# A change to a kernel

A Trainium2 kernel in raw Bass. Each change is traced through the code before it is run; then its result is given, and at the end why.

## The inputs

From the reference program:

~~~python
D_MODEL = 2048
BATCH = 1
SEQ = 256
DEPTH = 2
N_A_LAYERS = DEPTH // 2
N_B_LAYERS = DEPTH - N_A_LAYERS
SSM_WIDTH = D_MODEL // 2
SSM_GROUP = 16
SSM_GROUPS = SSM_WIDTH // SSM_GROUP
SSM_STATE = 64
DT_MIN = 0.001
DT_MAX = 0.1
N_HEADS = 16
HEAD_DIM = 128
N_KV_HEADS = 4
HEADS_PER_KV = N_HEADS // N_KV_HEADS
ATTN_WIDTH = N_HEADS * HEAD_DIM
KV_WIDTH = N_KV_HEADS * HEAD_DIM
N_BRANCH = 3
CMP_BLOCK = 32
CMP_STRIDE = 16
SEL_BLOCK = 64
N_SELECT = 16
WINDOW = 512
Q_BLOCK = 64
B_IN_WIDTH = ATTN_WIDTH * (1 + N_BRANCH) + N_BRANCH * N_HEADS
LN_EPS = 1e-5
DEEPNORM_ALPHA = (2 * DEPTH) ** 0.25
DEEPNORM_BETA = (8 * DEPTH) ** -0.25
MASK_VALUE = -1e30
FORCE_SCORE = 1e6
DEPTH_2 = 1
EPS = 1e-6
CHUNK = 64
A_HEADS = 8
A_DK = 128
A_DV = 128
A_WIDTH = A_HEADS * A_DV
B_QK_HEADS = 4
B_V_HEADS = 8
B_DK = 128
B_DV = 128
B_WIDTH = B_V_HEADS * B_DV
CONV = 4
B_CONV_CH = 2 * B_QK_HEADS * B_DK + B_WIDTH
MIX_WIDTH = A_WIDTH + B_WIDTH
P_HEADS = 8
N_KEYS = 128
P_DKEY = 256
def setup_inputs(seed=0):
    out = dict(first_inputs(seed))
    for name, value in second_inputs(seed + 1).items():
        if name != "x":
            out[name + "_2"] = value
    return out
def setup_inputs(seed=0):
    import zlib
    import numpy as np
    out = dict(_drawn_inputs(seed))
    spreads = {}
    factors = {'a_lam_re': 64.0,
     'a_lam_im': 29.016,
     'a_log_dt': 31.488,
     'a_b_re': 34.808,
     'a_b_im': 36.864,
     'a_c_re': 34.184,
     'a_c_im': 34.304,
     'a_b_glu': 61.037,
     'cmp_pos_k': 64.0,
     'cmp_pos_v': 8.0,
     'hgrn_norm_g_2': 57.886,
     'gdn_norm_g_2': 58.392,
     'final_norm_g_2': 24.596,
     'ffn_norm_g_2': 19.873}
    for name, (base, spread) in spreads.items():
        noise = np.random.default_rng([zlib.crc32(name.encode()), seed]).standard_normal(out[name].shape)
        drawn = base * np.exp(spread * noise) if base else spread * noise
        out[name] = jnp.asarray(drawn.astype(out[name].dtype))
    for name, factor in factors.items():
        out[name] = (out[name] * factor).astype(out[name].dtype)
    return out
~~~

## The kernel

This version passes the check below. Parts that the changes do not touch are left out, as marked.

~~~python
import itertools
from contextlib import ExitStack
import numpy as np
import concourse.bass as bass
from concourse import mybir
F32 = mybir.dt.float32
F32R = mybir.dt.float32r
BF16 = mybir.dt.bfloat16
U32 = mybir.dt.uint32
ALU = mybir.AluOpType
ACT = mybir.ActivationFunctionType
AX = mybir.AxisListType
P = 128
T = 256
TT = T // P
# ... lines 16 to 21 left out
BANKS = 3
BANK = 512
# ... lines 24 to 28 left out
NCMP, CSTRIDE, CBLOCK = (T - 32) // 16 + 1, 16, 32
# ... lines 30 to 37 left out
BVH, BQH = 8, 4
# ... lines 39 to 79 left out
    def __call__(self, ins, sem=None):
        sem = self.own if sem is None else sem
# ... lines 82 to 85 left out
class Kernel:
    def __init__(self, nc, ctx, ins, out):
        self.nc, self.ctx, self.ins, self.out, self.part = nc, ctx, ins, out, []
        self.mem = ctx.enter_context(nc.sbuf_tensor("mem", [P, MEM], F32))
        self.rounded = ctx.enter_context(nc.sbuf_tensor("rounded", [P, ROUNDED], F32R))
        self.ps = ctx.enter_context(nc.psum_tensor("ps", [P, 8, BANK], F32))
# ... lines 92 to 95 left out
        self.bank_free = self.sem("bank_free")
# ... lines 97 to 103 left out
    def sem(self, name):
        handle = self.nc.alloc_semaphore(name)
        self.part.append(handle)
        return handle
# ... lines 108 to 131 left out
    def stream(self, sp, upto, ahead=RAW):
        upto = min(PIECES * upto + ahead, PIECES * AT_EXPERTS + RAW)
        while self.issued < upto:
# ... lines 135 to 138 left out
            src = self.ins[name]
# ... lines 140 to 148 left out
            else:
                if i >= RAW:
                    sp.wait_ge(self.low_done, i - RAW + 1)
                sp.dma_start(self.raw(i % RAW), src[i + shift]).then_inc(self.landed[i % RAW], 16)
# ... lines 153 to 174 left out
        for n, (i, half, kk) in enumerate(KINDS[part % 2]):
# ... lines 176 to 187 left out
    def piece(self, pe, c, act, kind):
        t, part = divmod(c, PIECES)
        if part == 0:
            pe.wait_ge(self.bank_free, t + 1)
        pe.wait_ge(self.low_done, c + 1)
        self.piece_products(c, part, t % BANKS, act, kind).then_inc(self.multiplied, 1)
    def multiply(self, pe, first, n, act, kind, ready=None):
        def body(t, j, g):
            bank = (first + j) % BANKS
            pe.wait_ge(self.bank_free, g * BANKS + (first + j + 1))
# ... lines 198 to 204 left out
    def split_and_drain(self, eng, first, n, split, emit=None):
# ... lines 206 to 208 left out
        def drain(t, j, g):
            if emit:
                eng.wait_ge(self.multiplied, g * PIECES * BANKS + PIECES * (first + j + 1))
                emit((first + j) % BANKS, t).then_inc(self.bank_free, 1)
# ... lines 213 to 219 left out
        for tt in range(TT):
# ... lines 221 to 227 left out
        tt, c = divmod(b, 4)
# ... lines 229 to 231 left out
    def copy_turned(self, act, dst, full, high, tile):
        for b in range(8):
            act.wait_ge(full, b + 1)
            self.nc.scalar.copy(self.turned_bank(dst[0], b), self.bank(b, tile)).then_inc(high, 1)
# ... lines 236 to 240 left out
        for tt in range(TT):
# ... lines 242 to 253 left out
class Residual:
    def __init__(self, k, first, n, act, x, scale, dst, stats, loads):
        self.k, self.first, self.n, self.act, self.x, self.scale, self.dst = k, first, n, act, x, scale, dst
# ... lines 257 to 261 left out
    def drained(self, j):
        return self.first + j + 1 + BANKS
    def fetch(self, sp, upto):
        for i, (to, name, layer) in enumerate(self.loads):
            self.k.stream(sp, self.first + 2 + 2 * i, ahead=0)
            src = self.k.ins[name]
            sp.dma_start(to, src if layer is None else src[layer]).then_inc(self.rows_in, 16)
# ... lines 269 to 281 left out
    def high(self, act):
        k, n = self.k, self.n
        a = k.stepper(act, k.astep)
        def squares(j):
            act.wait_ge(k.bank_free, self.drained(j))
# ... lines 287 to 300 left out
    def low(self, dve):
# ... lines 302 to 305 left out
        for j in range(n + 1):
# ... lines 307 to 309 left out
            if j:
                t = self.first + j - 1
                dve.wait_ge(k.multiplied, PIECES * (t + 1))
                k.nc.vector.scalar_tensor_tensor(
                    out=rows(self.dst, j - 1), in0=rows(self.x, j - 1), scalar=self.scale,
                    in1=k.ps[:, t % BANKS, :].rearrange("p (a n) -> p a n", a=TT), op0=ALU.mult,
                    op1=ALU.add).then_inc(k.bank_free, 1)
                if self.scale != 1.0:
                    dve.wait_ge(k.bank_free, self.drained(j - 1))
# ... lines 319 to 324 left out
STEP = 4
# ... lines 326 to 331 left out
def s5_mixer(k):
    nc, ps, ins = k.nc, k.ps, k.ins
# ... lines 334 to 357 left out
    rows, dst = k.at(8192, 4096), k.at(12288, 4096)
# ... lines 359 to 362 left out
    half = lambda a, h: a[:, 1024 * h:1024 * h + 1024]
    x_in = [k.sem(f"x_landed_{n}") for n in range(PIECES)]
    x_high, x_low = k.sem("x_high"), k.sem("x_low")
    loaded, consts, bc_in, skip_in = (k.sem(n) for n in "s5_params consts_landed s5_matrices s5_channels".split())
# ... lines 367 to 374 left out
    powers, turned, b_copied, c_powers = (k.sem(n) for n in "b_powers b_turned b_copied c_powers".split())
# ... lines 376 to 382 left out
    S_BANK, Y_BANK = (4, 0), (4, 6)
# ... lines 384 to 387 left out
    with nc.Block() as block:
# ... lines 389 to 401 left out
        def _(act):
# ... lines 403 to 422 left out
            def make_dense(out, src, sem):
# ... lines 424 to 451 left out
            for t in range(N_A_IN):
# ... lines 453 to 458 left out
                dst, src = uz[:, t * BANK:(t + 1) * BANK], ps[:, t % BANKS, :]
                if t < N_A_IN // 2:
                    dst = dst.rearrange("p (b l n) -> p b l n", b=2, l=STEP)
                    src = src.rearrange("p (b n l) -> p b l n", b=2, l=STEP)
                nc.scalar.copy(dst, src).then_inc(k.bank_free, 1)
# ... lines 464 to 472 left out
            nc.scalar.copy(mz[:, :, 0:1], zero.unsqueeze(1).to_broadcast([P, 32, 1])).then_inc(decay_wide, 1)
# ... lines 474 to 479 left out
            for h in range(2):
                for s in range(4):
                    rows = slice(32 * s, 32 * s + 32)
                    dst = mats[h].rearrange("p (n c) -> p n c", c=P)[rows, :, 32 * s:32 * s + 32]
                    src = ps[rows, 2 + h, :].rearrange("p (n c) -> p n c", c=32)
                    nc.scalar.copy(dst, src).then_inc(m_copied, 1)
# ... lines 486 to 496 left out
            for h in range(2):
                act.wait_ge(y_sum, 2 * h + 2)
                for n in range(2):
                    j = 4 * h + 2 * n
                    dst = gel[:, j * T:(j + 2) * T].rearrange("p (b n l) -> p b l n", b=2, l=STEP)
                    src = ps[:, Y_BANK[h] + n, :].rearrange("p (b l n) -> p b l n", b=2, l=STEP)
                    nc.scalar.activation(dst, src, ACT.Gelu_apprx_tanh).then_inc(gelu_done, 1)
# ... lines 504 to 507 left out
            for n in range(N_GLU):
# ... lines 509 to 511 left out
                for sub in range(4):
# ... lines 513 to 516 left out
                    last.then_inc(k.bank_free if sub == 3 else sig_done, 1)
# ... lines 518 to 523 left out
        def _(pe):
            def turn(l):
                src = (bb, b2)[min(l, 1)]
# ... lines 527 to 584 left out
            def gated_pieces(first, n, parts, low, glu):
                for t in range(first, first + n):
                    pe.wait_ge(k.bank_free, t + 1)
# ... lines 588 to 612 left out
            pe.wait_ge(k.bank_free, AT_A_IN + 6 + BANKS)
            kernels()
            pe.wait_ge(k.bank_free, AT_A_IN + N_A_IN + BANKS)
# ... lines 616 to 630 left out
        def _(dve):
# ... lines 632 to 635 left out
            tt, ts_, stt = nc.vector.tensor_tensor, nc.vector.tensor_scalar, nc.vector.scalar_tensor_tensor
# ... lines 637 to 797 left out
            for h in range(2):
                dve.wait_ge(sig_done, 3 * h + 3)
                dve.wait_ge(k.bank_free, AT_GLU + h + 1 + BANKS)
# ... lines 801 to 805 left out
            for n in range(N_A_OUT):
# ... lines 807 to 810 left out
                for tt_ in range(TT):
# ... lines 812 to 816 left out
                    else:
                        last.then_inc(k.bank_free, 1)
                dve.wait_ge(k.bank_free, t + 1 + BANKS)
# ... lines 820 to 826 left out
ATT_SRC, GATE_LOW, ATT_OUT, OUTS = ATT + 1024, ATT + 4992, ATT + 3776, 7
# ... lines 828 to 836 left out
    for tt in range(TT):
# ... lines 838 to 843 left out
def attention(k):
    nc, ps = k.nc, k.ps
# ... lines 846 to 856 left out
    src = [k.at(ATT_SRC + CBLOCK * n_cmp * i, CBLOCK * n_cmp) for i in range(2)]
# ... lines 858 to 868 left out
    w_in, w_high, w_low, g_sum, g_done = (k.sem("gate_" + n) for n in "weights w_high w_low sum done".split())
    k_in, v_in, small_in, src_ready, hid_sum, hid_out, out_sum, c_out = (k.sem("cmp_" + n) for n in (
        "k_weights v_weights small_weights raised hidden_sum hidden_gelu sum copied").split())
    (masks, c_scores, c_raised, c_exp, c_norm, s_ready, m_ready, e_ready, turned, c_turned, pt_ready, ct_ready, o_ready,
     o_read, z_ready, y_ready, full, split) = (k.sem("att_" + n) for n in (
# ... lines 874 to 876 left out
    var, root, normed, h_full, h_high, h_low = (k.sem("ln1_" + n) for n in "var root rows turned high low".split())
    def drained(s):
        return AT_KV + s + 1 + BANKS
# ... lines 880 to 882 left out
        tt, h = STEPS[i]
# ... lines 884 to 894 left out
    with nc.Block() as block:
# ... lines 896 to 905 left out
        def _(pe):
            at = [0]
            def upto(p):
                for n in range(at[0], min(p, n_pieces)):
                    if n < PIECES:
                        pe.wait_ge(h_low, TT * (n + 1))
                    k.piece(pe, first + n, hT, kind(n))
                at[0] = max(at[0], p)
# ... lines 914 to 984 left out
            for j in range(HEADS // 2):
                upto(AT_CSCORES + PIECES * j)
                pe.wait_ge(c_out, 2)
                pe.wait_ge(k.bank_free, drained(N_KV + j))
# ... lines 989 to 1025 left out
        def _(act):
            a = k.stepper(act, k.astep)
            at = [0]
            def drain(s):
# ... lines 1030 to 1035 left out
                nc.scalar.copy(k.at(to, BANK), ps[:, (AT_KV + s) % BANKS, :]).then_inc(k.bank_free, 1)
            def upto(p):
                for n in range(at[0], min(p + HIGH_AHEAD, n_pieces)):
                    k.high(act, first + n)
                    if n >= PIECES + HIGH_AHEAD and (n - HIGH_AHEAD) % PIECES == 0:
                        drain((n - HIGH_AHEAD) // PIECES - 1)
                at[0] = max(at[0], min(p + HIGH_AHEAD, n_pieces))
# ... lines 1043 to 1070 left out
            def silu(m, b0, b1):
                act.wait_ge(k.bank_free, drained(N_KV + 8 + 3 * m + b1 - 1))
# ... lines 1073 to 1080 left out
            for p in range(1, AT_STEP[0]):
                upto(p)
                if p in AT_W1:
                    i, c = w1_parts[AT_W1.index(p)]
# ... lines 1085 to 1099 left out
            for p in range(AT_STEP[0], n_pieces + 1):
# ... lines 1101 to 1106 left out
                if p - 2 in AT_STEP:
                    exps(AT_STEP.index(p - 2))
                if p - 4 in AT_STEP:
                    copy(AT_STEP.index(p - 4))
                if p - 8 in AT_STEP:
                    scale(AT_STEP.index(p - 8))
                if p in AT_Z:
                    silu(AT_Z.index(p), 0, 3)
# ... lines 1115 to 1117 left out
            def y_high(j):
                act.wait_ge(full, j + 1)
                act.wait_ge(k.multiplied, first + n_pieces - 3 + j // 2)
                nc.scalar.copy(mh[:, j * BANK:(j + 1) * BANK], ps[:, Y_BANKS[j], :]).then_inc(split, 1)
# ... lines 1122 to 1130 left out
        def _(dve):
# ... lines 1132 to 1134 left out
            def upto(p):
                for n in range(at[0], min(p + LOW_AHEAD, n_pieces)):
                    k.low(dve, first + n)
                at[0] = max(at[0], min(p + LOW_AHEAD, n_pieces))
            def raise_source(i):
                dve.wait_ge(small_in, 64)
                dve.wait_ge(k.bank_free, drained(2 * i + 1))
                tiles = kv[:, 2 * i * BANK:(2 * i + 2) * BANK].rearrange("p (h t) -> p h t", t=T)
                places = src[i].rearrange("p (l h b) -> p l h b", l=CBLOCK, h=KVH)
                for h in range(KVH):
                    for half in range(2):
                        ls = slice(16 * half, 16 * half + 16)
                        blocks = tiles[:, h, 16 * half:16 * half + CSTRIDE * NCMP].rearrange("p (b l) -> p l b", l=CSTRIDE)
                        ins = tt_(places[:, ls, h, :], blocks,
                                  pos[i][:, ls].unsqueeze(2).to_broadcast([P, CSTRIDE, NCMP]), ALU.add)
                ins.then_inc(src_ready, 1)
            def raise_scores(tt):
# ... lines 1152 to 1154 left out
                v(tt_(c3, ps[:, 6 + tt, 0:240].rearrange("p (h n) -> p h n", n=NCMP),
                      cadd[:, tt * 16:tt * 16 + 15].unsqueeze(1).to_broadcast([P, HEADS, NCMP]), ALU.add))
                v(nc.vector.tensor_reduce(mx, c3, AX.X, ALU.max))
                v(tt_(c3, c3, mx.unsqueeze(2).to_broadcast([P, HEADS, NCMP]), ALU.subtract), c_raised)
            def normalise(tt):
# ... lines 1160 to 1162 left out
                v(tt_(c3, c3, cmul[:, tt * 16:tt * 16 + 15].unsqueeze(1).to_broadcast([P, HEADS, NCMP]), ALU.mult))
# ... lines 1164 to 1231 left out
            for p in range(AT_STEP[0] + 2, n_pieces):
                upto(p)
                if p - 2 in AT_STEP:
                    maxes(AT_STEP.index(p - 2))
                if p == AT_STEP[0] + 3:
                    normalise(1)
                if p - 5 in AT_STEP:
                    copy(AT_STEP.index(p - 5))
                if p in AT_GATED:
                    i = AT_GATED.index(p)
# ... lines 1242 to 1246 left out
            def y_low(j):
                dve.wait_ge(split, j + 1)
# ... lines 1249 to 1260 left out
    s5_mixer(k)
    attention(k)
BDK = 128
MIX_LOW, H3 = 32768, 34816
FFN_G, FFN_ST, FIN_SQ = 4096, 6144, 6656
H2, MIX = 0, 4096
AF, AQ, AI = 8192, 10240, 12288
PRB, QKV, TOK = 14336, 18432, 22528
CM, UM, TM, QM = 14336, 16384, 18432, 20480
NM, AM, QKT = 26624, 28672, 30720
MASKS, GDN_SMALL, BA, W_BETA, BETA_LOW = 32768, 34176, 34752, 34784, 35040
HG_LG, HG_TRI, GAINS, NORM_ST, HG_FAC, SQ = 35168, 35232, 35264, 35520, 35680, 35744
XN_LOW = 36896
KA, EN, ZB, ZA, HB, KTOK, HG_ST, HG_ATT, RESET, QA = (14336, 16384, 18432, 20480, 22528, 24576, 26624, 28672, 30720, 32768)
TRIU, TRIU_S, TRIL, TRIL_S, LEVELS = 0, P, 2 * P, 3 * P, 4 * P
# ... lines 1276 to 1282 stand in the diff
AT_MIX = PIECES * N_IN2 - 2
def second_mixers(k):
    nc, ps = k.nc, k.ps
    xT = k.split_x(XN_LOW)
    pre, h2, xn = k.at(18432, 4096), k.at(H2, 4096), k.at(8192, 4096)
    moments = k.at(LN2_ST + 96, 32)
    row_sums, msq, rms_roots, rms_rs = (moments[:, 16 + 2 * i:18 + 2 * i] for i in range(4))
    ln_var, ln_root, h2_ready, rows_summed, msq_ready, rms_root, normed_x, x_full, x_high, x_low = (k.sem("ln2_" + n) for n in (
        "var root rows sums means rms_root rms_rows turned high low").split())
    first, n_pieces = PIECES * AT_IN2, PIECES * N_IN2
    w, ba, parts = k.at(W_BETA, KC * 16), k.at(BA, 32), k.split_small(BETA_LOW, KC * 16)
    src, qkv, tok, cw = k.at(PRB, 4096), k.at(QKV, 4096), k.at(TOK, 4096), k.at(GDN_SMALL, 64)
    qkt, xt, nm, am = k.at(QKT, 2048), k.at(QKT, 2048), k.at(NM, 2048), k.at(AM, 2048)
    cm, um, tm, qm = k.at(CM, 2048), k.at(UM, 2048), k.at(TM, 2048), [k.at(QM, 1024), k.at(SQ, 1024)]
    sm = k.at(GDN_SMALL + 64, 512)
    rows = sm[:, 0:16]
    small = {name: sm[:, 16 + 16 * i:32 + 16 * i] for i, name in enumerate(
        "beta x relu low ex g gc ekd egc bg ss rs root na".split())}
    masks = k.at(MASKS, 11 * P)
    levels = masks[:, LEVELS:]
    kd, vn, state, r, oq = qm[0], qm[1], k.at(CM, 1024), k.at(CM + 1024, 1024), k.at(NM, 1024)
# ... lines 1304 to 1307 left out
    half = lambda a, f: a[:, f * 1024:(f + 1) * 1024]
# ... lines 1309 to 1312 left out
    spread = lambda name, tt: small[name][:, tt * 8:tt * 8 + 8].unsqueeze(2).to_broadcast([P, BVH, P])
# ... lines 1314 to 1323 left out
    mixT = mh, ml = k.split_x(MIX_LOW)
    w_in, w_high, w_low, b_sum, ba_ready, conv_in, masks_in, row_in, lb_in, gains_in = (k.sem("mx_" + n) for n in (
        "beta_weights beta_w_high beta_w_low beta_sum beta_copied conv_weights masks rows lower_bounds gains").split())
    conv, conv_pool, silu, turned, copied = (k.sem("cv_" + n) for n in
                                             "convolved convolved_on_pool silu turned copied".split())
    (beta_done, soft_in, soft_exp, soft_add, soft_ln, a_exp, ss_in, ss_root, normed, qk_turned, qk_copied, gc_in, gc_sum,
# ... lines 1330 to 1337 stand in the diff
    (lb_exp, sig, f_ready, logged, centred, exps, scaled, kturned, kt_ready, att_ready, att_masked, ds_ready,
     ho_ready, hs_ready, fac_in, ho_copied) = (k.sem("hg_" + n) for n in (
         "lb_ready sigmoids f_ready log_f centred exps scaled turned k_tokens att_ready att_masked ds_ready "
         "out_ready state_ready fac_in out_copied").split())
    squared, mean, root, gated, full, split = (k.sem("gn_" + n) for n in
                                               "squares means roots gated mix_turned mix_high".split())
    def drained(s):
        return AT_IN2 + s + 1 + BANKS
# ... lines 1346 to 1351 left out
    with nc.Block() as block:
        @block.sync
        def _(sp):
            sp.dma_start(w, k.ins["w_beta"]).then_inc(w_in, 16)
            sp.dma_start(cw, k.ins["conv_w"]).then_inc(conv_in, 16)
# ... lines 1357 to 1365 left out
        def _(pe):
            at = [0]
            def upto(p):
                for n in range(at[0], p):
                    if n < PIECES:
                        pe.wait_ge(x_low, TT * (n + 1))
                    k.piece(pe, first + n, xT, kind(n))
                at[0] = max(at[0], p)
            def turn(n):
                b, tt = divmod(n, 2)
                bank = 4 + n if n < 4 else 3
                pe.wait_ge(silu, 4 * b + 4)
                if n < 4:
# ... lines 1379 to 1389 stand in the diff
                                          stop=True)
                return mm
            block_of = lambda b, n: ps[:, b + n // 4, (n % 4) * P:(n % 4) * P + P]
            head = lambda a, h: a[:, h * P:(h + 1) * P]
            k.turn_rows(pe, xn, normed_x, x_full, AT_IN2)
            upto(AT_BETA)
# ... lines 1396 to 1407 left out
            for n in range(4):
                upto(AT_TURN[n])
# ... lines 1410 to 1412 left out
            pe.wait_ge(copied, 4)
            for n in range(4):
                for j in range(2):
                    for tt in range(TT):
                        c = 2 * n + j
                        mm = nc.tensor.transpose(ps[:, 4 + n, j * T + tt * P:j * T + tt * P + P],
                                                 tok[:, tt * D + c * P:tt * D + c * P + P], k.ident)
                mm.then_inc(qk_turned, 1)
            upto(AT_KK)
# ... lines 1422 to 1439 stand in the diff
            upto(AT_TURN[5])
            turn(5)
            for lv in range(1, NL):
                for f in range(2):
                    p = AT_LEVELS + 4 * (lv - 1) + 2 * f
                    upto(p)
                    pe.wait_ge(u_done, 2 * lv + f)
                    pe.wait_ge(c_ready, 2 * lv + f + 1)
# ... lines 1448 to 1450 left out
                    mm.then_inc(q_sum, 1)
                    if lv > 1:
                        for n in range(8):
                            to = f * 1024 + n * P
                            mm = nc.tensor.transpose(block_of(6, n), um[:, to:to + P], k.ident)
                        mm.then_inc(u_turned, 1)
                    upto(p + 1)
                    pe.wait_ge(q_copied, 2 * (lv - 1) + f + 1)
                    pe.wait_ge(t_done, 2 * (lv - 1) + f + 1)
                    for n in range(8):
# ... lines 1461 to 1466 stand in the diff
            pe.wait_ge(u_done, 2 * NL)
            pe.wait_ge(v_scaled, TT)
            eight(4, lambda h: head(um, h), lambda h: head(v_of(0), h)).then_inc(vn_sum, 1)
            upto(AT_STATE)
            pe.wait_ge(vn_ready, 1)
            pe.wait_ge(kd_ready, 1)
            eight(6, lambda h: head(kd, h), lambda h: head(vn, h)).then_inc(s_sum, 1)
            eight(4, lambda h: head(am, h), lambda h: head(vn, h)).then_inc(o_sum, 1)
# ... lines 1475 to 1477 left out
            k1 = lambda h: qkt[:, (BQH + h // 2) * T + P:(BQH + h // 2) * T + 2 * P]
            q1 = lambda h: qkt[:, (h // 2) * T + P:(h // 2) * T + 2 * P]
# ... lines 1480 to 1487 left out
            eight(4, lambda h: head(am, 8 + h), lambda h: head(vn, h)).then_inc(o_sum, 1)
# ... lines 1489 to 1507 left out
            pe.wait_ge(k.bank_free, drained(19))
# ... lines 1509 to 1560 left out
        def _(act):
            a = k.stepper(act, k.astep)
            at = [0]
            def drain(s):
# ... lines 1565 to 1569 left out
                else:
                    dst = z[1 if s < 24 else 0].rearrange("p (t n) -> p t n", t=TT)
                    ins = nc.scalar.activation(dst[:, :, 256 * (s % 4):256 * (s % 4) + 256],
                                               bank.rearrange("p (t n) -> p t n", t=TT), ACT.Silu)
                ins.then_inc(k.bank_free, 1)
            def upto(p):
                for n in range(at[0], min(p + HIGH_AHEAD, n_pieces)):
                    k.high(act, first + n)
                    if n >= PIECES + HIGH_AHEAD and (n - HIGH_AHEAD) % PIECES == 0:
                        drain((n - HIGH_AHEAD) // PIECES - 1)
                at[0] = max(at[0], min(p + HIGH_AHEAD, n_pieces))
            def convolved(s):
                for j in (2 * s, 2 * s + 1):
                    if j % 4 == 3:
                        act.wait_ge(conv_pool, j // 4 + 1)
                    else:
                        act.wait_ge(conv, j - j // 4 + 1)
                    nc.scalar.activation(qkv[:, j * T:(j + 1) * T], qkv[:, j * T:(j + 1) * T], ACT.Silu).then_inc(silu, 1)
            def turn_out(n):
                b, tt = divmod(n, 2)
                act.wait_ge(turned, n + 1)
                nc.scalar.copy(tok[:, tt * D + b * BANK:tt * D + (b + 1) * BANK],
                               ps[:, 4 + n if n < 4 else 3, :]).then_inc(copied, 1)
# ... lines 1593 to 1618 left out
            convolved(0)
            upto(12)
            act.wait_ge(d_ready, 1)
            a(nc.scalar.activation(nm, nm, ACT.Exp, scale=-1.0), d_exp)
            upto(13)
            a(nc.scalar.activation(am, am, ACT.Exp), d_exp)
# ... lines 1625 to 1627 left out
            convolved(1)
            upto(AT_TURN[1])
# ... lines 1630 to 1633 left out
            convolved(2)
            upto(21)
            convolved(3)
            upto(AT_TURN[3])
# ... lines 1638 to 1642 left out
            convolved(4)
            upto(AT_QK)
            for n in range(4):
                act.wait_ge(qk_turned, n + 1)
                nc.scalar.copy(qkt[:, n * BANK:(n + 1) * BANK], ps[:, 4 + n, :]).then_inc(qk_copied, 1)
            upto(29)
            convolved(5)
            upto(AT_TURN[4])
            turn_out(4)
            upto(AT_TURN[5])
            turn_out(5)
            for lv in range(1, NL):
                for f in range(2):
                    i = 2 * (lv - 1) + f
# ... lines 1657 to 1665 stand in the diff
            upto(AT_VALUES)
            act.wait_ge(vn_sum, 1)
            nc.scalar.copy(vn, wide(4)).then_inc(vn_ready, 1)
            upto(AT_STATE)
            act.wait_ge(s_sum, 1)
            nc.scalar.copy(state, wide(6)).then_inc(s_ready, 1)
# ... lines 1672 to 1677 left out
            act.wait_ge(k.bank_free, drained(11))
# ... lines 1679 to 1721 left out
            def mix_high(i):
# ... lines 1723 to 1725 left out
                nc.scalar.copy(mh[:, b * BANK:(b + 1) * BANK], ps[:, MIX_BANKS[i], :]).then_inc(split, 1)
# ... lines 1727 to 1734 left out
        def _(pool):
# ... lines 1736 to 1740 left out
            for j in range(3, 16, 4):
                pool.wait_ge(k.bank_free, drained(j // 2))
                x, y = src[:, j * T:(j + 1) * T], qkv[:, j * T:(j + 1) * T]
                wj = [cw[:, 4 * j + n:4 * j + n + 1] for n in range(4)]
                g(tt_(y, x, wj[3].to_broadcast([P, T]), ALU.mult))
                for n in range(3):
                    s = 3 - n
                    g(tt_(part[:, s:], x[:, 0:T - s], wj[n].to_broadcast([P, T - s]), ALU.mult))
                    g(tt_(y[:, s:], y[:, s:], part[:, s:], ALU.add), conv_pool if n == 2 else None)
        @block.vector
        def _(dve):
            v = k.stepper(dve, k.vstep)
            tt_, ts_, stt = nc.vector.tensor_tensor, nc.vector.tensor_scalar, nc.vector.scalar_tensor_tensor
            at = [0]
            def upto(p):
                for n in range(at[0], min(p + LOW_AHEAD, n_pieces)):
                    k.low(dve, first + n)
                at[0] = max(at[0], min(p + LOW_AHEAD, n_pieces))
            def convolve(j):
                upto(2 * j + 6 - j % 2)
                if j % 4 == 3:
                    return
                dve.wait_ge(k.bank_free, drained(j // 2))
                x, y = src[:, j * T:(j + 1) * T], qkv[:, j * T:(j + 1) * T]
                wj = [cw[:, 4 * j + n:4 * j + n + 1] for n in range(4)]
                v(ts_(y, x, wj[3], None, ALU.mult))
                for n in range(3):
# ... lines 1768 to 1773 stand in the diff
            k.norm_moments(v, k.at(LN2_ST, 96), 48, moments, ln_var)
            g, b, g_x = k.at(LN2_G, 2048), k.at(LN2_B, 2048), k.at(RMS_G, 2048)
            def mean_square(tt):
                dve.wait_ge(rows_summed, tt + 1)
                v(ts_(msq[:, tt:tt + 1], row_sums[:, tt:tt + 1], 1.0 / D, EPS, ALU.mult, ALU.add), msq_ready)
# ... lines 1779 to 1804 left out
            dt = rows[:, 8:16].unsqueeze(1).to_broadcast([P, TT, 8])
# ... lines 1806 to 1808 left out
            v(ts_(small["relu"], small["x"], 0.0, None, ALU.max))
            v(ts_(small["low"], small["x"], -1.0, None, ALU.mult))
# ... lines 1811 to 1813 left out
            v(ts_(small["ex"], small["ex"], 1.0, None, ALU.add), soft_add)
            dve.wait_ge(a_exp, 1)
            v(ts_(small["na"][:, 0:8], small["na"][:, 0:8], -1.0, None, ALU.mult))
# ... lines 1817 to 1820 left out
            v(ts_(oml, lb, -1.0, 1.0, ALU.mult, ALU.add))
# ... lines 1822 to 1824 left out
            v(tt_(th(small["g"]), th(small["relu"]), small["na"][:, 0:8].unsqueeze(1).to_broadcast([P, TT, 8]), ALU.mult),
              gc_in)
            v(nc.vector.tensor_copy(m3(xt), small["g"].unsqueeze(2).to_broadcast([P, 16, P])), gb_ready)
            dve.wait_ge(conv_in, 16)
            convolve(0)
            convolve(1)
# ... lines 1831 to 1835 left out
            v(tt_(m3(nm), m3(ps[:, 4:8, :].rearrange("p b n -> p (b n)")),
                  small["gc"].unsqueeze(2).to_broadcast([P, 16, P]), ALU.subtract), gr_read)
            v(nc.vector.tensor_copy(small["ekd"].unsqueeze(2), m3(nm)[:, :, P - 1:P]))
            v(ts_(am, nm, 0.0, None, ALU.min))
            upto(AT_GR + 1)
            v(ts_(nm, nm, 0.0, None, ALU.max), d_ready)
            convolve(2)
            convolve(3)
            upto(14)
            mk = lambda o: masks[:, o:o + P].unsqueeze(1).to_broadcast([P, 16, P])
            dve.wait_ge(masks_in, 32)
            dve.wait_ge(d_exp, 1)
            v(tt_(m3(nm), m3(nm), mk(TRIL_S), ALU.mult))
            convolve(4)
            convolve(5)
# ... lines 1851 to 1854 left out
            v(tt_(m3(nm), m3(nm), small["beta"].unsqueeze(2).to_broadcast([P, 16, P]), ALU.mult))
            convolve(6)
            upto(18)
            dve.wait_ge(d_exp, 2)
            v(tt_(m3(am), m3(am), mk(TRIU), ALU.mult))
            convolve(7)
            upto(22)
            dve.wait_ge(copied, 4)
            x4 = xt.rearrange("p (t c d) -> p t c d", t=TT, d=P)
            v(tt_(x4, qk4, qk4, ALU.mult))
# ... lines 1865 to 1871 stand in the diff
            v(ts_(q_rs, q_rs, float(BDK) ** -0.5, None, ALU.mult))
# ... lines 1873 to 1888 stand in the diff
            for f in range(2):
                level_mask(0, f)
# ... lines 1891 to 1913 stand in the diff
                    upto(AT_LEVELS + 2 * i)
                    if lv > 1:
                        dve.wait_ge(u_turned, i - 1)
                        v(nc.vector.tensor_copy(half(tm, f), wide(6)), t_done)
                    dve.wait_ge(du_sum, i + 1)
                    v(tt_(half(um, f), half(um, f), wide(4), ALU.subtract), u_done)
# ... lines 1920 to 1925 stand in the diff
                        v(tt_(tok4[:, tt, 8:16, :], tok4[:, tt, 8:16, :],
                              small["beta"][:, tt * 8:tt * 8 + 8].unsqueeze(2).to_broadcast([P, 8, P]), ALU.mult),
                          v_scaled)
                    if i == 10:
                        kt = tok[:, 512:1024].rearrange("p (h d) -> p h d", h=BQH).unsqueeze(2).to_broadcast(
                            [P, BQH, 2, P])
                        ek = small["ekd"][:, 0:8].rearrange("p (h r) -> p h r", r=2).unsqueeze(3).to_broadcast(
                            [P, BQH, 2, P])
                        v(tt_(kd.rearrange("p (h r d) -> p h r d", h=BQH, r=2), kt, ek, ALU.mult), kd_ready)
# ... lines 1935 to 1948 left out
            for f in range(2):
                upto(AT_OUT1 + 4 + f)
                dve.wait_ge(sig, 2 * f + 2)
                for h in range(4 * f, 4 * f + 4):
                    bh = hb[:, h * T:(h + 1) * T]
                    v(ts_(bh, bh, oml[:, h:h + 1], lb[:, h:h + 1], ALU.mult, ALU.add), f_ready if h % 4 == 3 else None)
# ... lines 1955 to 1958 left out
            for f in range(2):
# ... lines 1960 to 1963 left out
                v(tt_(fh.unsqueeze(2), last, mid, ALU.subtract))
# ... lines 1965 to 1967 left out
            for f in range(2):
                upto(AT_OUT1 + 13 + 2 * f)
                dve.wait_ge(k.bank_free, drained(15))
                dve.wait_ge(exps, 2 * f + 2)
                v(tt_(half(qa, f), half(qa, f), half(aq, f), ALU.mult), scaled)
                for h in range(4 * f, 4 * f + 4):
                    kh = ka[:, h * T:(h + 1) * T]
                    v(stt(out=kh, in0=kh, scalar=oml[:, h:h + 1], in1=en[:, h * T:(h + 1) * T], op0=ALU.mult,
# ... lines 1976 to 1979 left out
            for tt in range(TT):
                for c in range(NCH):
                    rs = slice(CH * c, CH * c + CH)
                    v(tt_(att[tt][rs].rearrange("p (h s) -> p h s", s=P)[:, :, CH * c:CH * c + CH],
                          ps[rs, 3, tt * 256:tt * 256 + 256].rearrange("p (h c) -> p h c", c=CH),
                          tri[rs].unsqueeze(1).to_broadcast([CH, AH, CH]), ALU.mult),
                      att_masked if c == NCH - 1 else None)
            def means(i):
                v(ts_(nst[:, 32 + 16 * i:48 + 16 * i], nst[:, 16 * i:16 * i + 16], 1.0 / P, EPS, ALU.mult, ALU.add), mean)
            def one_over(i):
                v(nc.vector.reciprocal(nst[:, 96 + 16 * i:112 + 16 * i], nst[:, 64 + 16 * i:80 + 16 * i]))
            def rooted(i, tt):
                own = m3(mix[:, tt * D + i * 1024:tt * D + i * 1024 + 1024])
                o = 96 + 16 * i + 8 * tt
                v(tt_(own, own, nst[:, o:o + 8].unsqueeze(2).to_broadcast([P, 8, P]), ALU.mult))
                v(tt_(own, own, gains[:, i * P:(i + 1) * P].unsqueeze(1).to_broadcast([P, 8, P]), ALU.mult))
# ... lines 1996 to 2024 left out
            dve.wait_ge(k.bank_free, drained(23))
# ... lines 2026 to 2035 left out
            def gates_of(n):
                dve.wait_ge(k.bank_free, drained(24 + n))
                for tt in range(TT):
                    gate(0, tt, 256 * n, 256)
            def mix_low(i):
                b = MIX_TURN[i]
                dve.wait_ge(split, i + 1)
# ... lines 2043 to 2069 left out
def sixteen(k, v, values, out, index):
    vector = k.nc.vector
    v(vector.max(out[:, 0:8], values))
    v(vector.max_index(index[:, 0:8], out[:, 0:8], values))
    v(vector.match_replace(values, out[:, 0:8], values, LOWEST))
    v(vector.max(out[:, 8:16], values))
    v(vector.max_index(index[:, 8:16], out[:, 8:16], values))
def peer(k):
    nc, ps = k.nc, k.ps
# ... lines 2079 to 2081 left out
    k.spilled, f_mean, f_root, normed, h_full, h_high, h_low = (k.sem("fn_" + n) for n in (
        "rows_spilled means roots rows turned high low").split())
    final, f_rows = k.at(10240, 4096), k.at(8192, 2048)
    fin_in, fin_squared, fin_mean, fin_root, fin_recip, fin_scaled, out_first, out_second, out_stored = (
        k.sem("fin_" + n) for n in "rows squares means roots reciprocals scaled first second stored".split())
# ... lines 2087 to 2105 left out
    keys_in, copied, sums, raised, e_done, chosen, turned, e_out = (k.sem("pq_" + n) for n in (
        "keys copied sums raised exps chosen turned turned_out").split())
    dist = [k.at(GDIST + P * b, P) for b in range(2)]
    rows_ready, last_row, cols_ready, product, placed, merged = (k.sem("gm_" + n) for n in (
        "rows_ready last_row_ready cols_ready product placed merged").split())
    stored, gelu_done, gated, g_high, g_low, y_full, y_free, reloaded = (k.sem("ex_" + n) for n in (
        "stored gelu_done gated g_high g_low y_full y_free rows_reloaded").split())
# ... lines 2113 to 2116 left out
    PER = 2 * PIECES * BODY
# ... lines 2118 to 2146 left out
    with nc.Block() as block:
        @block.sync
        def _(sp):
            def load(c, tile, part, m=0, looped=False):
                sp.wait_ge(k.low_done, m * PER + (c - RAW + 1))
                at_ = PIECES * tile + part
                src = (k.ins["experts"][bass.ds(m * PER + at_, 1)].rearrange("a p n -> (a p) n") if looped
                       else k.ins["experts"][at_])
                sp.dma_start(k.raw(c % RAW), src).then_inc(k.landed[c % RAW], 16)
# ... lines 2156 to 2177 left out
        def _(pe):
            def scores(h):
                pe.wait_ge(k.bank_free, AT_WQ + h + 1 + BANKS)
                if h >= 5:
                    pe.wait_ge(copied, h - 4)
# ... lines 2183 to 2218 left out
            def turn(i):
                pe.wait_ge(chosen, i + 1)
                if i == 0:
                    pe.wait_ge(copied, PH)
# ... lines 2223 to 2298 left out
        def _(act):
# ... lines 2300 to 2304 left out
            def copy(h):
                act.wait_ge(sums, h + 1)
                nc.scalar.copy(sc.rearrange("p (t n) -> p t n", t=TT)[:, :, h * 256:(h + 1) * 256],
                               ps[:, 3 + h % 5, :].rearrange("p (t n) -> p t n", t=TT)).then_inc(copied, 1)
# ... lines 2309 to 2361 left out
            for h in range(PH):
# ... lines 2363 to 2368 left out
                nc.scalar.copy(qry[:, h * BANK:(h + 1) * BANK], ps[:, (AT_WQ + h) % BANKS, :]).then_inc(k.bank_free, 1)
# ... lines 2370 to 2411 left out
        def _(dve):
            v = k.stepper(dve, k.vstep)
            tt_, ts_ = nc.vector.tensor_tensor, nc.vector.tensor_scalar
# ... lines 2415 to 2421 left out
            def best_keys(h):
                dve.wait_ge(copied, h + 1)
# ... lines 2424 to 2440 left out
            for h in range(PH):
                for n in range(PIECES):
                    if h or n >= RAW:
                        k.low(dve, PIECES * (AT_WQ + h) + n)
                    if h >= 3:
                        if n == 0:
                            dve.wait_ge(copied, h - 2)
                        best_row(h - 3, n)
            low(2)
            dve.wait_ge(copied, PH - 2)
# ... lines 2451 to 2582 left out
            ts_(final[:, 0:3 * BANK], final[:, 0:3 * BANK], fin[:, 14:15], None, ALU.mult).then_inc(out_first, 1)
# ... lines 2584 to 2662 left out
def build(nc, shapes):
    ins = {name: nc.dram_tensor(name, shape, F32, kind="ExternalInput").ap() for name, shape in shapes.items()}
# ... lines 2665 to 2675 left out
~~~

## The check

Each version is built for the chip and then run in the instruction-level simulator with its race detector on. The run must end, and the outputs must be finite and agree with the reference within bounds. A version can fail by a data race, a semaphore race, a deadlock, NaN or inf, wrong values, a read of memory that it has not written, or a refusal by the build. The simulator fills memory that was never written with NaN and refuses most reads of bytes that still belong to an earlier tile.

## Change 1, to the kernel above

~~~diff
--- before.py
+++ after.py
@@ -1276,7 +1276,8 @@
 NL = 7
 HG_CH = T // CH
 AT_BETA, AT_GC, AT_GR, AT_QK, AT_KK, AT_FIRST, AT_LEVELS = 3, 9, 11, 28, 30, 32, 36
-AT_TURN = (15, 15, 23, 23, 31, 33, 43, 45)
+AT_TURN = (17, 17, 23, 23, 31, 33, 47, 49)
+AT_QKEYS = (41, 43)
 AT_VALUES = AT_LEVELS + 4 * (NL - 1)
 AT_STATE, AT_READ, AT_VALUES1, AT_OUT1 = AT_VALUES + 1, AT_VALUES + 3, AT_VALUES + 5, AT_VALUES + 6
 AT_ATT, AT_KTURN, AT_CHUNKS, CHUNK_GAP = AT_OUT1 + 17, AT_OUT1 + 18, AT_OUT1 + 21, 2
@@ -1330,8 +1331,8 @@
      gc_copied, gb_ready, gr_sum, gr_read, d_ready, d_exp, e_ready, v_scaled) = (k.sem("gg_" + n) for n in (
          "beta low exp one_plus log a_exp squares roots normed qk_turned qk_copied g_ready gc_sum gc_copied g_spread "
          "gc_rows rows_read diffs exps small_exp values_scaled").split())
-    (kk_sum, n_ready, c_ready, q_sum, q_copied, du_sum, t_done, u_done, first_turned, u_turned) = (k.sem("gs_" + n) for n in (
-        "kk_sum n_ready c_ready q_sum q_copied du_sum t_done u_done c0_turned u_turned").split())
+    (kk_sum, n_ready, c_ready, q_sum, q_copied, du_sum, t_done, u_done, first_turned, u_turned, qk_sum, qk_read) = (k.sem("gs_" + n) for n in (
+        "kk_sum n_ready c_ready q_sum q_copied du_sum t_done u_done c0_turned u_turned qk_sum qk_read").split())
     (vn_sum, vn_ready, kd_ready, o_sum, s_sum, s_ready, ks_sum, r_ready, qs_sum, qs_read, o0_out, o1_out) = (
         k.sem("go_" + n) for n in (
             "values_sum values kd_ready out_sum state_sum state ks_sum r_ready qs_sum qs_read out0_copied out1").split())
@@ -1379,11 +1380,22 @@
                     pe.wait_ge(gr_read, 1)
                 else:
                     pe.wait_ge(copied, n)
+                if n == 6:
+                    pe.wait_ge(qk_read, TT)
                 for j in range(4):
                     c = 4 * b + j
                     mm = nc.tensor.transpose(ps[:, bank, j * P:(j + 1) * P], qkv[:, c * T + tt * P:c * T + tt * P + P],
                                              k.ident)
                 mm.then_inc(turned, 1)
+            def query_keys(tt):
+                pe.wait_ge(copied, 6)
+                if tt:
+                    pe.wait_ge(qk_read, tt)
+                for h in range(BQH):
+                    q_at, k_at = h * T + tt * P, (BQH + h) * T + tt * P
+                    mm = nc.tensor.matmul(ps[:, 3, h * P:(h + 1) * P], qkt[:, k_at:k_at + P], qkt[:, q_at:q_at + P],
+                                          start=True, stop=True)
+                mm.then_inc(qk_sum, 1)
             def eight(b, lhs, rhs):
                 for h in range(BVH):
                     mm = nc.tensor.matmul(ps[:, b + h // 4, (h % 4) * P:(h % 4) * P + P], lhs(h), rhs(h), start=True,
@@ -1422,18 +1434,16 @@
             pe.wait_ge(qk_copied, 4)
             for tt in range(TT):
                 for h in range(BQH):
-                    q_at, k_at = h * T + tt * P, (BQH + h) * T + tt * P
+                    k_at = (BQH + h) * T + tt * P
                     mm = nc.tensor.matmul(ps[:, 4 + tt, h * P:(h + 1) * P], qkt[:, k_at:k_at + P], qkt[:, k_at:k_at + P],
                                           start=True, stop=True)
-                    mm = nc.tensor.matmul(ps[:, 6 + tt, h * P:(h + 1) * P], qkt[:, k_at:k_at + P],
-                                          qkt[:, q_at:q_at + P], start=True, stop=True)
                 mm.then_inc(kk_sum, 1)
             upto(AT_TURN[4])
             turn(4)
             for f in range(2):
                 upto(AT_FIRST + f)
                 pe.wait_ge(c_ready, f + 1)
-                pe.wait_ge(n_ready, 4)
+                pe.wait_ge(n_ready, 2)
                 for n in range(8):
                     mm = nc.tensor.transpose(block_of(4 + 2 * f, n), cm[:, f * 1024 + n * P:f * 1024 + n * P + P], k.ident)
                 mm.then_inc(first_turned, 1)
@@ -1461,6 +1471,8 @@
                         to = f * 1024 + n * P
                         mm = nc.tensor.matmul(block_of(4, n), tm[:, to:to + P], head(qm[f], n), start=True, stop=True)
                     mm.then_inc(du_sum, 1)
+                    if p + 1 in AT_QKEYS:
+                        query_keys(AT_QKEYS.index(p + 1))
                     if p + 1 in AT_TURN[6:]:
                         turn(6 + AT_TURN[6:].index(p + 1))
             upto(AT_VALUES)
@@ -1657,9 +1669,9 @@
                     upto(AT_LEVELS + 2 * i)
                     act.wait_ge(q_sum, i + 1)
                     nc.scalar.copy(qm[f], wide(4)).then_inc(q_copied, 1)
-                    if i in (0, 2):
+                    if i in (2, 4):
                         upto(AT_LEVELS + 2 * i + 1)
-                        convolved(6 + i // 2)
+                        convolved(5 + i // 2)
                     if AT_LEVELS + 2 * i + 1 in AT_TURN[6:]:
                         upto(AT_LEVELS + 2 * i + 1)
                         turn_out(6 + AT_TURN[6:].index(AT_LEVELS + 2 * i + 1))
@@ -1768,6 +1780,10 @@
                     s = 3 - n
                     v(stt(out=y[:, s:], in0=x[:, 0:T - s], scalar=wj[n], in1=y[:, s:], op0=ALU.mult, op1=ALU.add),
                       conv if n == 2 else None)
+            def by_product(dst, f, b):
+                two = half(dst, f).rearrange("p (h r s) -> p h r s", h=BQH, r=2)
+                return tt_(two, ps[:, b, :].rearrange("p (h s) -> p h s", h=BQH).unsqueeze(2).to_broadcast(
+                    [P, BQH, 2, P]), two, ALU.mult)
             def level_mask(lv, f):
                 mask = levels[:, lv * P:(lv + 1) * P].unsqueeze(1).to_broadcast([P, 8, P])
                 v(tt_(m3(half(cm, f)), m3(half(nm, f)), mask, ALU.mult), c_ready)
@@ -1865,7 +1881,9 @@
             upto(23)
             v(nc.vector.tensor_reduce(th(small["ss"]), x4, AX.X, ALU.add))
             v(ts_(small["ss"], small["ss"], EPS, None, ALU.add), ss_in)
+            upto(24)
             convolve(8)
+            upto(25)
             dve.wait_ge(ss_root, 1)
             v(nc.vector.reciprocal(small["rs"], small["root"]))
             q_rs = th(small["rs"])[:, :, 0:4]
@@ -1873,16 +1891,13 @@
             for tt in range(TT):
                 v(tt_(qk4[:, tt], qk4[:, tt], small["rs"][:, tt * 8:tt * 8 + 8].unsqueeze(2).to_broadcast([P, 8, P]),
                       ALU.mult), normed)
-                upto(25 + tt)
+                upto(26)
             for j in (9, 10, 11):
                 convolve(j)
             upto(28)
             for f in range(2):
                 dve.wait_ge(kk_sum, f + 1)
-                for b, dst in ((4 + f, nm), (6 + f, am)):
-                    two = half(dst, f).rearrange("p (h r s) -> p h r s", h=BQH, r=2)
-                    v(tt_(two, ps[:, b, :].rearrange("p (h s) -> p h s", h=BQH).unsqueeze(2).to_broadcast(
-                        [P, BQH, 2, P]), two, ALU.mult), n_ready)
+                v(by_product(nm, f, 4 + f), n_ready)
             upto(29)
             eye = k.ident.unsqueeze(1).to_broadcast([P, 8, P])
             dve.wait_ge(conv_pool, 2)
@@ -1891,23 +1906,12 @@
                 upto(30 + f)
             for f in range(2):
                 v(tt_(m3(half(tm, f)), eye, m3(half(cm, f)), ALU.subtract), t_done)
-                convolve(12 + f)
+                upto(32 + f)
             for f in range(2):
                 dve.wait_ge(first_turned, f + 1)
-                dve.wait_ge(conv_pool, 3 + f)
-                if f == 1:
-                    j = 14
-                    dve.wait_ge(k.bank_free, drained(7))
-                    x, y = src[:, j * T:(j + 1) * T], qkv[:, j * T:(j + 1) * T]
-                    wj = [cw[:, 4 * j + n:4 * j + n + 1] for n in range(4)]
-                    v(ts_(y, x, wj[3], None, ALU.mult))
-                    for n in range(3):
-                        s = 3 - n
-                        v(stt(out=y[:, s:], in0=x[:, 0:T - s], scalar=wj[n], in1=y[:, s:], op0=ALU.mult, op1=ALU.add),
-                          conv if n == 2 else None)
                 v(tt_(m3(half(um, f)), eye, m3(wide(4 + 2 * f)), ALU.subtract), u_done)
                 level_mask(1, f)
-                upto(32 + f)
+                upto(34 + f)
             for lv in range(1, NL):
                 for f in range(2):
                     i = 2 * (lv - 1) + f
@@ -1920,6 +1924,11 @@
                     if lv < NL - 1:
                         upto(AT_LEVELS + 2 * i + 1)
                         level_mask(lv + 1, f)
+                    if i < 3:
+                        convolve(12 + i)
+                    if i in (3, 4):
+                        dve.wait_ge(qk_sum, i - 2)
+                        v(by_product(am, i - 3, 3), qk_read)
                     if i in (7, 9):
                         tt = (i - 7) // 2
                         dve.wait_ge(copied, 8)
~~~

### Trace

1. The hunks, in order.
 - Constants: `AT_TURN` slots 0, 1, 6 and 7 move to 17, 17, 47 and 49. `AT_QKEYS = (41, 43)` is new.
 - Semaphores: `qk_sum` and `qk_read` are added.
 - PE helpers: `turn(6)` gains a wait on `qk_read`. `query_keys(tt)` writes bank 3 from `qkt`.
 - PE kk part: the q·k products into banks 6 and 7 go, and the `n_ready` wait drops from 4 to 2.
 - PE level loop: a call to `query_keys` is added.
 - ACT: `convolved(6)` and `convolved(7)` move from i = 0, 2 to i = 2, 4.
 - DVE helper: `by_product(dst, f, b)` is added.
 - DVE before the levels: `upto` positions shift, and the kk part now scales only `nm`.
 - DVE around `tm` and `um`: `convolve(12 + f)`, the wait `conv_pool, 3 + f`, and the inline j = 14 convolution with its `drained(7)` wait are removed.
 - DVE level loop: `convolve(12 + i)` is added for i < 3, and `by_product(am, i - 3, 3)` for i = 3, 4.

2. Trip positions. In the level loop i = 2(lv-1)+f and p = 36 + 2i, so p+1 = 37 + 2i. Position 41 is i = 2, 43 is i = 3, 47 is i = 5 and 49 is i = 6. Both `query_keys` calls and `turn(6)`, `turn(7)` are reached within i = 0..11. All the tuple positions are odd and are hit.

3. Is bank 3 free for `query_keys(0)`? `turn(4)` and `turn(5)` write bank 3 (`bank = 4 + n if n < 4 else 3`). `pe.wait_ge(copied, 6)` covers `turn_out(5)`, the last reader. `query_keys(1)` waits `qk_read` 1, and `turn(6)` waits `qk_read` 2. Each rewrite follows its reader. The product streams use `BANKS = 3`, banks 0 to 2. This closes. The four matmuls take disjoint columns of the bank and each is a complete group with `start=True`, so the clearing of written bits destroys nothing.

4. Does the new handshake cycle? On PE at i = 3, `du_sum` reaches 4 before `query_keys(1)` waits `qk_read` 1. DVE at i = 3 passes `du_sum` 4, then waits `qk_sum` 1, which PE raised at i = 2, and raises `qk_read` to 1. DVE at i = 4 waits `qk_sum` 2, raised by PE at i = 3. PE at i = 5 waits `qk_read` 2, given at DVE i = 4. No cycle.

5. Does moving SiLU lock the transposes? `turn(6)` has b = 3 and waits `silu` 16. ACT reaches that in `convolved(7)` at i = 4, before PE needs it at i = 5. `convolved(6)` at i = 2 takes j = 12, 13, whose DVE work is at i = 0, 1. `convolved(7)` takes j = 14, from i = 2, and j = 15 by `conv_pool` 4. DVE needs `copied` 8 only at i = 7, and `turn(7)` is at i = 6. This closes.

6. Is `by_product` legal and is `am` ready for its readers? It has one PSUM input (bank 3) and one SBUF input, and writes SBUF; the PSUM page of the Trainium skill allows VectorE one tensor input from PSUM. Neither `qkt` nor `am` is named by a level-loop write other than this one. The first printed reader of `am` on PE follows `kd_ready`, raised at DVE i = 10, after i = 3 and 4. `n_ready` now gets exactly two increments, matching its wait of 2.

7. Now the moved convolutions. `src = k.at(PRB, 4096)` with PRB = 14336 spans columns 14336 to 18432. `um = k.at(UM, 2048)` with UM = 16384 spans 16384 to 18432. With T = 256, chunk j starts at 14336 + 256j:
 - j = 8..11 is 16384 to 17408, which is `half(um, 0)`;
 - j = 12..15 is 17408 to 18432, which is `half(um, 1)`.
 The question is whether all reads of those chunks end before `um` is first written.

8. The f = 0 half. The removed wait was `conv_pool` 3, for j = 11. ACT runs `convolved(5)`, whose j = 11 case waits `conv_pool` 3, and the resulting `silu` 12 is waited on by PE in `turn(4)` (b = 2). That turn precedes `first_turned`, on which DVE waits. The Pool read of j = 11 is therefore still ordered through ACT and PE. DVE's own j = 8, 9, 10 stand earlier in its program, and ACT's waits on `conv` in `convolved(4)` and `convolved(5)` put them on the same route. This half closes.

9. The f = 1 half. DVE now runs `dve.wait_ge(first_turned, 2)` and at once `v(tt_(m3(half(um, f)), eye, m3(wide(4 + 2 * f)), ALU.subtract), u_done)`, writing 17408 to 18432. Chunk j = 15 is at 18176 to 18432. Pool reads it in `g(tt_(y, x, wj[3]...` and the three following products, after `pool.wait_ge(k.bank_free, drained(7))`. What makes DVE wait for those reads?
 - The direct wait `conv_pool, 4` is gone; `conv_pool, 2` remains.
 - The transitive route is ACT's `convolved(7)`, now at i = 4, after this write.
 - PE before `first_turned` 2 has needed only `silu` 12, `c_ready` and `n_ready`.
 No edge from Pool's fourth chunk reaches the DVE write.

10. The other accesses of that half. Chunks j = 14, 15 are filled by an ACT drain raising `bank_free`, and the removed `dve.wait_ge(k.bank_free, drained(7))` ordered it before the write. The drain's destination line and `k.low` are left out, so whether another edge covers the fill is open; step 9 does not need it. DVE itself then reads the same columns: at i = 0 `convolve(12)` reads `src[:, 3072:3328]`, which is 17408 to 17664, already holding `eye - c0^T`. The same follows for j = 13 and 14, feeding `qkv`, SiLU, and the value tokens. Even a lucky schedule gives wrong values.

11. Could the chunks be elsewhere? `qkv` chunks 12..15 are 21504 to 22528, clear of `tm` (18432 to 20480) and `qm[0]` (20480 to 21504), so the destination is safe. The source is not: the diff leaves PRB and UM alone, and `convolve` still takes `x` from `src`.

12. Weighing. Bank 3 and the new semaphores close. The fault is the deferral of j = 12..14 and the loss of `conv_pool` 4 past the first write of `half(um, 1)`. DVE's write and Pool's reads of 18176 to 18432 have no ordering on any schedule, which a race detector reports during the run. The wrong convolutions would show only in outputs afterwards. The forecast is a data race.

Verdict before the run: it fails with a data race (chance of passing: 4 in 100).

### Result

The version failed with a data race.

~~~text
RaceCondition: Single-core race (core 0)
WRITE(mem) without proper synchronization with prior op READ(mem) which is Pool instruction #32, but this WRITE is only synchronized with Pool instructions through #31.
Prior Instruction I-17496 :  PL TensorTensor wait:S[bank_free]>=77 out=[dt.float32@mem_set+29072:[[45776, 128], [1, 256]]] in=[dt.float32@mem_set+24976:[[45776, 128], [1, 256]], dt.float32@mem_set+41039:[[45776, 128], [0, 256]]] op=AluOpType.mult  update:S[pool_step]++1
Current Instruction I-17821 : DVE TensorTensor wait:S[gs_c0_turned]>=2 out=[dt.float32@mem_set+24208:[[45776, 128], [1, 1024]]] in=[dt.float32@mem_set:[[45776, 128], [0, 8], [1, 128]], dt.float32@ps_set+3072:[[4096, 128], [1, 1024]]] op=AluOpType.subtract  update:S[gs_u_done]++1
~~~

## Trying a fix

Step 9 found this: the message's DVE write waiting on `gs_c0_turned` is `half(um, 1)`, and Pool instruction #32 is the read of chunk 15 that `conv_pool` 4 guarded. A repair can restore that wait and, by step 10, put `convolve` 12 to 14 before the write.

~~~diff
--- before.py
+++ after.py
@@ -1910,4 +1910,8 @@
             for f in range(2):
                 dve.wait_ge(first_turned, f + 1)
+                if f == 1:
+                    for j in (12, 13, 14):
+                        convolve(j)
+                    dve.wait_ge(conv_pool, 4)
                 v(tt_(m3(half(um, f)), eye, m3(wide(4 + 2 * f)), ALU.subtract), u_done)
                 level_mask(1, f)
@@ -1925,6 +1929,4 @@
                         upto(AT_LEVELS + 2 * i + 1)
                         level_mask(lv + 1, f)
-                    if i < 3:
-                        convolve(12 + i)
                     if i in (3, 4):
                         dve.wait_ge(qk_sum, i - 2)
~~~

All reads of chunks 12 to 15 now precede the write of `half(um, 1)`; `drained(7)` inside `convolve(14)` orders the last fill too. The later SiLU and the `query_keys` handshake stay, and `conv` still rises in chunk order. `convolve(14)` asks for `upto(34)`, already done at f = 0. ACT's `upto(33)` precedes `turn_out(5)`, so its likely drain of tile 7 should not deadlock. A hidden fault in the later bank 3 work is the main risk. Chance of passing: 84 in 100.

The patched version passed the check.

The pass confirms that the reads of chunks 12 to 15 now come before the write of `half(um, 1)`; on a chip the patched version was not run. It cures the fault, giving up the move of `convolve` 12 to 14 into the level loop while the bank 3 products and later SiLU stay. That `drained(7)` orders the fill, and the drain timing, rest on left-out lines.

## Why change 1 failed

Two views of one memory need order between the last read through one and the first write through the other. The Trainium skill's architecture page calls unsynchronised access by independent engines a real hazard. Before the change, the wait on `conv_pool` and DVE's earlier convolutions protected these columns. A chip would be harmed: besides the race, `convolve(12)` reads columns that `um` has already replaced.

The trace in hindsight. Step 9 decided it, on the layout set out in step 7. Step 8's view that the f = 0 half is covered through ACT and PE fits the passing run, which leaves out a direct wait for that half.

A phrase in step 9 is false. It says PE "has needed only `silu` 12, `c_ready` and `n_ready`"; the printed code also makes PE wait on others, such as `copied` 4 in `turn(4)` and `qk_copied` 4. Neither of those two carries Pool's chunk 15, and the message confirms the missing order.

Step 10's second fault, the late reads of chunks 12 to 14, never showed as a message of its own; the patched version removes it by placing those convolutions before the write. Its doubt about the fill rests on left-out lines, and `convolve(14)` brings the `drained(7)` wait back before the write. What steps 3 and 4 closed on bank 3 and the `qk_sum`/`qk_read` handshake fits the passing run, which keeps those lines.

To carry over. When a change delays work that reads a buffer, or drops a wait beside it, compute the column ranges of every view laid over that buffer. Then check that the first write through the other view is still ordered after the last read on each engine.
